# A change to a kernel

A Trainium2 kernel in Tile for eight cores. Each change is traced through the code before it is run; then its result is given, and at the end why.

## The reference

~~~python
import math
import jax, jax.numpy as jnp
from jax import lax
import numpy as np
D_MODEL = 1024
BATCH = 1
SEQ = 1024
DEPTH = 1
CHUNK = 64
Q_BLOCK = 128
SPARSE_Q_BLOCK = 64
D_MIX = D_MODEL
A_HEADS = 4
A_QK_DIM = 64
A_V_DIM = 2 * A_QK_DIM
A_WIDTH = A_HEADS * A_V_DIM
A_QK_WIDTH = A_HEADS * 2 * A_QK_DIM
B_HEADS = 8
B_HEAD_DIM = 64
B_WIDTH = B_HEADS * B_HEAD_DIM
IDX_HEADS = 4
IDX_DIM = 64
TOPK_MAX = 256
N_BUCKETS = 32
MAX_DISTANCE = 128
N_BIAS_HEADS = A_HEADS + B_HEADS
EPS = 1e-6
SPLIT_SIZES = (A_QK_WIDTH, A_QK_WIDTH, A_WIDTH, A_WIDTH,
               B_WIDTH, B_WIDTH, B_WIDTH, B_WIDTH,
               IDX_HEADS * IDX_DIM, IDX_DIM, IDX_HEADS)
D_IN_PROJ = sum(SPLIT_SIZES)
kernel_name = "hybrid_diffattn_dsa_streaming_block"
def rmsnorm(x, w):
    xf = x.astype(jnp.float32)
    y = xf * lax.rsqrt(jnp.mean(xf * xf, axis=-1, keepdims=True) + EPS)
    return (y * w.astype(jnp.float32)).astype(x.dtype)
def t5_bucket(rel):
    nb = N_BUCKETS // 2
    ret = jnp.where(rel > 0, nb, 0)
    n = jnp.abs(rel)
    max_exact = nb // 2
    nf = jnp.maximum(n, 1).astype(jnp.float32)
    large = max_exact + (jnp.log(nf / max_exact) / math.log(MAX_DISTANCE / max_exact)
                         * (nb - max_exact)).astype(jnp.int32)
    large = jnp.minimum(large, nb - 1)
    return ret + jnp.where(n < max_exact, n, large)
def diff_attention(q1, q2, k1, k2, v, lam, bias_table):
    B, S, H, dv = v.shape
    pos = jnp.arange(S, dtype=jnp.int32)
    scale = A_QK_DIM ** -0.5
    def block(i):
        start = i * Q_BLOCK
        qb1 = lax.dynamic_slice_in_dim(q1, start, Q_BLOCK, axis=1)
        qb2 = lax.dynamic_slice_in_dim(q2, start, Q_BLOCK, axis=1)
        qpos = start + jnp.arange(Q_BLOCK, dtype=jnp.int32)
        rel = pos[None, :] - qpos[:, None]
        bias = jnp.transpose(bias_table[t5_bucket(rel)], (2, 0, 1)).astype(jnp.float32)
        allowed = (pos[None, :] // CHUNK) <= (qpos[:, None] // CHUNK)
        def probs(qb, k):
            s = jnp.einsum('bqhd,bkhd->bhqk', qb, k).astype(jnp.float32) * scale + bias
            s = jnp.where(allowed, s, -jnp.inf)
            return jax.nn.softmax(s, axis=-1)
        p = probs(qb1, k1) - lam * probs(qb2, k2)
        return jnp.einsum('bhqk,bkhd->bqhd', p.astype(v.dtype), v)
    out = lax.map(block, jnp.arange(S // Q_BLOCK))
    return jnp.transpose(out, (1, 0, 2, 3, 4)).reshape(B, S, H, dv)
def dsa_attention(q, k, v, iq, ik, iw, bias_table, k_sel):
    B, S, H, D = v.shape
    pos = jnp.arange(S, dtype=jnp.int32)
    scale = D ** -0.5
    idx_scale = (IDX_HEADS ** -0.5) * (IDX_DIM ** -0.5)
    gather = jax.vmap(lambda kk, ss: kk[ss])
    def block(i):
        start = i * SPARSE_Q_BLOCK
        qb = lax.dynamic_slice_in_dim(q, start, SPARSE_Q_BLOCK, axis=1)
        iqb = lax.dynamic_slice_in_dim(iq, start, SPARSE_Q_BLOCK, axis=1)
        iwb = lax.dynamic_slice_in_dim(iw, start, SPARSE_Q_BLOCK, axis=1)
        qpos = start + jnp.arange(SPARSE_Q_BLOCK, dtype=jnp.int32)
        allowed = (pos[None, :] // CHUNK) <= (qpos[:, None] // CHUNK)
        idx_logits = jnp.einsum('bqhd,bkd->bqhk', iqb, ik).astype(jnp.float32)
        score = jnp.einsum('bqh,bqhk->bqk', iwb.astype(jnp.float32) * idx_scale,
                           jax.nn.relu(idx_logits))
        score = jnp.where(allowed[None], score, -jnp.inf)
        _, sel = lax.top_k(score, k_sel)
        valid = (sel // CHUNK) <= (qpos[None, :, None] // CHUNK)
        kg = gather(k, sel)
        vg = gather(v, sel)
        s = jnp.einsum('bqhd,bqkhd->bhqk', qb, kg).astype(jnp.float32) * scale
        rel = sel - qpos[None, :, None]
        bias = jnp.transpose(bias_table[t5_bucket(rel)], (0, 3, 1, 2)).astype(jnp.float32)
        s = jnp.where(valid[:, None], s + bias, -jnp.inf)
        p = jax.nn.softmax(s, axis=-1)
        return jnp.einsum('bhqk,bqkhd->bqhd', p.astype(v.dtype), vg)
    out = lax.map(block, jnp.arange(S // SPARSE_Q_BLOCK))
    return jnp.transpose(out, (1, 0, 2, 3, 4)).reshape(B, S, H, D)
def hybrid_layer(x, norm_w, w_in, w_out, lq1, lk1, lq2, lk2, subln_w, rel_bias, layer_idx):
    B, S, _ = x.shape
    h = rmsnorm(x, norm_w)
    proj = jnp.einsum('bsd,de->bse', h, w_in)
    split_at = np.cumsum(SPLIT_SIZES)[:-1].tolist()
    aq, ak, av, ag, bq, bk, bv, bg, iq, ik, iw = jnp.split(proj, split_at, axis=-1)
    aq = aq.reshape(B, S, A_HEADS, 2, A_QK_DIM)
    ak = ak.reshape(B, S, A_HEADS, 2, A_QK_DIM)
    av = av.reshape(B, S, A_HEADS, A_V_DIM)
    lambda_init = 0.8 - 0.6 * math.exp(-0.3 * layer_idx)
    lam = (jnp.exp(jnp.sum(lq1.astype(jnp.float32) * lk1.astype(jnp.float32)))
           - jnp.exp(jnp.sum(lq2.astype(jnp.float32) * lk2.astype(jnp.float32)))
           + lambda_init)
    ao = diff_attention(aq[..., 0, :], aq[..., 1, :], ak[..., 0, :], ak[..., 1, :], av,
                        lam, rel_bias[:, :A_HEADS])
    ao = rmsnorm(ao, subln_w) * (1.0 - lambda_init)
    ao = ao.reshape(B, S, A_WIDTH) * jax.nn.silu(ag)
    k_sel = min(TOPK_MAX, S // 4)
    bo = dsa_attention(bq.reshape(B, S, B_HEADS, B_HEAD_DIM),
                       bk.reshape(B, S, B_HEADS, B_HEAD_DIM),
                       bv.reshape(B, S, B_HEADS, B_HEAD_DIM),
                       iq.reshape(B, S, IDX_HEADS, IDX_DIM), ik, iw,
                       rel_bias[:, A_HEADS:], k_sel)
    bo = bo.reshape(B, S, B_WIDTH) * jax.nn.silu(bg)
    y = jnp.einsum('bse,ed->bsd', jnp.concatenate([ao, bo], axis=-1), w_out)
    return x + y
def setup_float32(seed: int = 0) -> dict:
    key = jax.random.key(0)
    ks = jax.random.split(key, 12)
    f32 = jnp.float32
    x = jax.random.normal(ks[0], (BATCH, SEQ, D_MODEL), f32)
    norm_w = 1.0 + 0.01 * jax.random.normal(ks[1], (DEPTH, D_MODEL), f32)
    w_in = jax.random.normal(ks[2], (DEPTH, D_MODEL, D_IN_PROJ), f32) * D_MODEL ** -0.5
    w_out = jax.random.normal(ks[3], (DEPTH, D_MIX, D_MODEL), f32) * D_MIX ** -0.5
    lambda_q1 = 0.1 * jax.random.normal(ks[4], (DEPTH, A_QK_DIM), f32)
    lambda_k1 = 0.1 * jax.random.normal(ks[5], (DEPTH, A_QK_DIM), f32)
    lambda_q2 = 0.1 * jax.random.normal(ks[6], (DEPTH, A_QK_DIM), f32)
    lambda_k2 = 0.1 * jax.random.normal(ks[7], (DEPTH, A_QK_DIM), f32)
    subln_w = 1.0 + 0.01 * jax.random.normal(ks[8], (DEPTH, A_V_DIM), f32)
    rel_bias = 0.5 * jax.random.normal(ks[9], (N_BUCKETS, N_BIAS_HEADS), f32)
    final_norm_w = 1.0 + 0.01 * jax.random.normal(ks[10], (D_MODEL,), f32)
    return {"x": x, "norm_w": norm_w, "w_in": w_in, "w_out": w_out,
            "lambda_q1": lambda_q1, "lambda_k1": lambda_k1,
            "lambda_q2": lambda_q2, "lambda_k2": lambda_k2,
            "subln_w": subln_w, "rel_bias": rel_bias, "final_norm_w": final_norm_w}
def reference_float32(x, norm_w, w_in, w_out, lambda_q1, lambda_k1, lambda_q2, lambda_k2,
              subln_w, rel_bias, final_norm_w):
    for l in range(DEPTH):
        x = hybrid_layer(x, norm_w[l], w_in[l], w_out[l], lambda_q1[l], lambda_k1[l],
                         lambda_q2[l], lambda_k2[l], subln_w[l], rel_bias, l)
    return rmsnorm(x, final_norm_w)
_drawn_inputs = setup_float32
def setup_float32(seed=0):
    import zlib
    import numpy as np
    out = dict(_drawn_inputs(seed))
    spreads = {}
    factors = {'norm_w': 6.452,
     'lambda_k1': 5.597,
     'lambda_q2': 5.953,
     'subln_w': 8.0,
     'final_norm_w': 5.843}
    for name, (base, spread) in spreads.items():
        noise = np.random.default_rng([zlib.crc32(name.encode()), seed]).standard_normal(out[name].shape)
        drawn = base * np.exp(spread * noise) if base else spread * noise
        out[name] = __import__('jax').numpy.asarray(drawn.astype(out[name].dtype))
    for name, factor in factors.items():
        out[name] = (out[name] * factor).astype(out[name].dtype)
    return out
def setup_inputs():
    return {k: jnp.asarray(v).astype(jnp.bfloat16) for k, v in setup_float32(0).items()}
def reference(**inputs):
    out = reference_float32(**{k: v.astype(jnp.float32) for k, v in inputs.items()})
    return jax.tree.map(lambda v: v.astype(jnp.bfloat16), out)
~~~

## The kernel

This version passes the check below. Lines that stand in the diff are not repeated here, as marked.

~~~python
from contextlib import ExitStack
import numpy as np
import ml_dtypes
import concourse.bass as bass
from concourse import mybir
from concourse.libnrt import PhysicalAddress
from concourse.replica_groups import get_dma_mask_from_physical, logical_to_physical_core_id
F32 = mybir.dt.float32
F16 = mybir.dt.float16
BF = mybir.dt.bfloat16
ACT = mybir.ActivationFunctionType
ALU = mybir.AluOpType
AX = mybir.AxisListType
GROUPS = [list(range(8))]
BUCKET_STEPS = [(-90, 14), (-63, 13), (-45, 12), (-31, 11), (-22, 10), (-15, 9), (-11, 8), (-7, 7), (-6, 6),
                (-5, 5), (-4, 4), (-3, 3), (-2, 2), (-1, 1), (0, 0), (1, 17), (2, 18), (3, 19), (4, 20), (5, 21),
                (6, 22), (7, 23), (8, 24), (12, 25), (16, 26), (23, 27), (32, 28), (46, 29), (64, 30), (91, 31)]
# ... lines 18 to 25 stand in the diff
    return {}
def _bucket_onehot():
    rel = np.arange(-255, 129)
    b = np.full(rel.shape, 15)
    for start, v in BUCKET_STEPS:
        b[rel >= start] = v
    e = np.zeros((32, rel.size), np.float32)
    e[b, np.arange(rel.size)] += 1.0
    e[15, :] -= 1.0
    return e.astype(ml_dtypes.bfloat16)
def _norm_ppf(q):
    from statistics import NormalDist
# ... lines 38 to 52 stand in the diff
    V, S, G, T, D = nc.vector, nc.scalar, nc.gpsimd, nc.tensor, nc.sync
    x, w_in, w_out = ins["x"], ins["w_in"], ins["w_out"]
    out = outs[0]
    eye = np.eye(128, dtype=np.float32)
    c_idh = nc.inline_tensor(np.concatenate([eye, eye[::-1]], 1).astype(np.float16), "c_idh")
    c_oneh = nc.inline_tensor(_bucket_onehot(), "c_oneh")
    c_row = nc.inline_tensor(_row_table(), "c_row")
    c_iota = nc.inline_tensor(np.broadcast_to(np.arange(1024, dtype=np.float16), (128, 1024)).copy(), "c_iota")
    bias_dram = nc.dram_tensor("bias_scratch", [12, 384], F16)
    pid_s = nc.sync.partition_id()
    pid_t = nc.tensor.partition_id()
    wv = w_in[0].rearrange("(k p) e -> p k e", p=128)
    with tc.sbuf_pool(name="per", bufs=1) as per, tc.sbuf_pool(name="wk", bufs=2) as wk, \
            tc.sbuf_pool(name="sm", bufs=4) as sm:
        early = ExitStack()
        ps = early.enter_context(tc.psum_pool(name="ps", bufs=2))
        pt = early.enter_context(tc.psum_pool(name="pt", bufs=2))
        po = early.enter_context(tc.psum_pool(name="po", bufs=2))
        def P(shape, dt, name, tag=None):
            return per.tile(shape, dt, name=name, tag=tag or name)
        xown = P([128, 1024], BF, "xown")
        D.dma_start(out=xown[:], in_=x[0][bass.ds(pid_s * 128, 128), :])
        nwb = P([128, 1024], BF, "nwb", "g_nwb")
        D.dma_start(out=nwb[:], in_=ins["norm_w"][0].partition_broadcast(128))
        idhx = P([128, 256], F16, "idhx")
        D.dma_start(out=idhx[:], in_=c_idh[:, :])
        idh, exh = idhx[:, 0:128], idhx[:, 128:256]
# ... lines 80 to 86 stand in the diff
        oneh = P([32, 384], BF, "oneh")
        D.dma_start(out=oneh[:], in_=c_oneh[:, :])
        relb = P([32, 12], BF, "relb")
        D.dma_start(out=relb[:], in_=ins["rel_bias"][:, :])
        wkq = P([128, 8, 256], BF, "wkq")
        for dst, off in ((0, OFF["bk"]), (64, OFF["ak"]), (128, OFF["bq"]), (192, OFF["aq"])):
# ... lines 93 to 100 stand in the diff
        S.copy(out=bsb[:], in_=pb[0:12, 0:384])
        D.dma_start(out=bias_dram[:, :], in_=bsb[:])
        junk = wk.tile([128, 1024], BF, name="junk")
        r_ = P([128, 1], F32, "r_")
        S.activation(out=junk[:], in_=xown[:], func=ACT.Square, accum_out=r_[:])
        V.tensor_scalar(out=r_[:], in0=r_[:], scalar1=1.0 / 1024, scalar2=1e-6, op0=ALU.mult, op1=ALU.add)
        G.tensor_tensor(out=r_[:], in0=r_[:], in1=mhalf[:, 0:1], op=ALU.pow)
        h32 = P([128, 1024], F32, "h32", "g_h32")
        hhi = P([128, 1024], F16, "hhi", "g_hhi")
        hlo = P([128, 1024], F16, "hlo", "g_hlo")
        hT = P([128, 8, 128], F16, "hT")
        lT = P([128, 8, 128], F16, "lT", "g_lT")
        tph = pt.tile([128, 8, 128], F16, name="tp", tag="t")
        tpl = pt.tile([128, 8, 128], F16, name="tp", tag="t")
        for n in range(2):
            sl = slice(n * 512, (n + 1) * 512)
            V.scalar_tensor_tensor(out=h32[:, sl], in0=xown[:, sl], scalar=r_[:], in1=nwb[:, sl], op0=ALU.mult, op1=ALU.mult)
            S.copy(out=hhi[:, sl], in_=h32[:, sl])
            for k in range(n * 4, n * 4 + 4):
                T.transpose(tph[:, k, :], hhi[:, k * 128:(k + 1) * 128], idh)
            V.tensor_tensor(out=hlo[:, sl], in0=h32[:, sl], in1=hhi[:, sl], op=ALU.subtract)
            V.tensor_copy(out=hT[:, n * 4:n * 4 + 4, :], in_=tph[:, n * 4:n * 4 + 4, :])
            for k in range(n * 4, n * 4 + 4):
                T.transpose(tpl[:, k, :], hlo[:, k * 128:(k + 1) * 128], idh)
            S.copy(out=lT[:, n * 4:n * 4 + 4, :], in_=tpl[:, n * 4:n * 4 + 4, :])
        kp = po.tile([128, 512], F32, name="o")
        for g, src in enumerate((hT, lT)):
            for k in range(8):
                T.matmul(kp[:, 0:68], lhsT=src[:, k, :], rhs=widx[:, k, 256:324], start=(g == 0 and k == 0), stop=(g == 1 and k == 7))
        khl = P([128, 128], F16, "khl")
        iw = P([128, 4], F32, "iw")
        S.copy(out=khl[:, 0:64], in_=kp[:, 0:64])
        V.tensor_tensor(out=khl[:, 64:128], in0=kp[:, 0:64], in1=khl[:, 0:64], op=ALU.subtract)
        V.tensor_copy(out=iw[:], in_=kp[:, 64:68])
        tpk = pt.tile([128, 8, 128], F16, name="tp", tag="t")
        T.transpose(tpk[:, 0, :], khl[:], idh)
        kidx = P([128, 128], F16, "kidx")
        V.tensor_copy(out=kidx[:], in_=tpk[:, 0, :])
        KA3 = P([128, 8, 128], F16, "KA")
        KA = KA3[:].rearrange("p r f -> p (r f)")
        hA, hB = P([128, 8, 512], F16, "hA"), P([128, 8, 512], F16, "hB")
        with tc.collective(replica_groups=GROUPS, shared_outs=[KA3[:], hA[:], hB[:]], sems=3) as cc:
            ra, rb, rc = cc.sems
            ib = cc.remote_dma_broadcast_einops(hA[:], hT[:, 0:4, :].rearrange("p k q -> p (k q)"), remote_sem=rb, repeat="R p f -> S p R f")
            ia = cc.remote_dma_broadcast_einops(KA3[:], kidx[:], remote_sem=ra, repeat="R p f -> S p R f")
            ic = cc.remote_dma_broadcast_einops(hB[:], hT[:, 4:8, :].rearrange("p k q -> p (k q)"), remote_sem=rc, repeat="R p f -> S p R f")
            cc.wait_inc(rb, ib, acquire=[hA[:]])
            cc.wait_inc(ra, ia, acquire=[KA3[:]])
            cc.wait_inc(rc, ic, acquire=[hB[:]])
        hv = [t_[:].rearrange("p r (k q) -> p r k q", k=4) for t_ in (hA, hB)]
        wo = P([128, 8, 1024], BF, "wo")
        wvg = P([128, 8, 320], BF, "wvg")
        G.tensor_copy(out=wvg[:, 0, 0:1], in_=hB[:, 0, 0:1])
        for dst, n, off in ((0, 128, (pid_s // 2) * 128 + OFF["av"]), (128, 64, pid_s * 64 + OFF["bv"]),
                            (192, 64, pid_s * 64 + OFF["ag"]), (256, 64, pid_s * 64 + OFF["bg"])):
            D.dma_start(out=wvg[:, :, dst:dst + n], in_=wv[:, :, bass.ds(off, n)])
        hank = P([128, 256], F16, "hank")
        src = bias_dram[bass.ds(pid_s // 2, 1), :]
        D.dma_start(out=hank[:], in_=bass.AP(src.tensor, src.offset, [[1, 128], [1, 256]]))
        G.memset(hank[64:128, 192:256], NEG)
        bd = bias_dram[:, :]
        hankB = P([128, 8, 256], F16, "hankB")
        D.dma_start(out=hankB[:], in_=bass.AP(bd.tensor, 4 * 384, [[1, 128], [384, 8], [1, 256]]))
        lamt = P([128, 4, 64], BF, "lamt")
        subw = P([128, 128], BF, "subw")
        fnw = P([128, 1024], BF, "fnw")
        G.tensor_copy(out=subw[:, 0:1], in_=hB[:, 0, 0:1])
        G.tensor_copy(out=fnw[:, 0:1], in_=hB[:, 0, 0:1])
        G.tensor_copy(out=wo[:, 0, 0:1], in_=hB[:, 0, 0:1])
        D.dma_start(out=subw[:], in_=ins["subln_w"][0].partition_broadcast(128))
        D.dma_start(out=wo[:], in_=w_out[0].rearrange("(k p) e -> p k e", p=128))
        D.dma_start(out=fnw[:], in_=ins["final_norm_w"][:].partition_broadcast(128))
        qp = po.tile([128, 512], F32, name="o")
        for g, src in enumerate((hT, lT)):
            for k in range(8):
                T.matmul(qp[:, 0:256], lhsT=src[:, k, :], rhs=widx[:, k, 0:256], start=(g == 0 and k == 0), stop=(g == 1 and k == 7))
        qd = P([128, 4, 128], F16, "qd")
        ql = P([128, 4, 64], F16, "ql")
        q3 = qp[:, 0:256].rearrange("p (h d) -> p h d", h=4)
        S.copy(out=qd[:, :, 0:64], in_=q3)
        S.copy(out=qd[:, :, 64:128], in_=q3)
        V.tensor_tensor(out=ql[:], in0=q3, in1=qd[:, :, 0:64], op=ALU.subtract)
        tpq = pt.tile([128, 8, 128], F16, name="tp", tag="t")
        for h in range(4):
            T.transpose(tpq[:, h, :], qd[:, h, :], idh)
            T.transpose(tpq[0:64, 4 + h, :], ql[:, h, :], idh)
        QA = P([128, 4, 128], F16, "QA")
        QB = P([64, 4, 128], F16, "QB")
        V.tensor_copy(out=QA[:], in_=tpq[:, 0:4, :])
        S.copy(out=QB[:], in_=tpq[0:64, 4:8, :])
        ext = P([128, 1], F32, "ext")
        V.scalar_tensor_tensor(out=ext[:], in0=khl[:, 0:1], scalar=0.0, in1=rowt[:, 0:1], op0=ALU.mult, op1=ALU.add)
        pen = P([128, 1024], F32, "pen")
        V.tensor_scalar(out=pen[:], in0=iota[:], scalar1=ext[:], scalar2=-1e30, op0=ALU.is_ge, op1=ALU.mult)
        alw = P([128, 1024], BF, "alw")
        V.tensor_scalar(out=alw[:], in0=iota[:], scalar1=ext[:], scalar2=None, op0=ALU.is_lt)
        sc = P([128, 1024], F32, "sc", "g_sc")
        eq = P([128, 1024], F16, "eq", "g_hhi")
        s1, s2 = P([128, 2], F32, "s1"), P([128, 2], F32, "s2")
        for n in range(2):
            sl = slice(n * 512, (n + 1) * 512)
            for h in range(4):
                lp = po.tile([128, 512], F32, name="o") if h % 2 else pt.tile([128, 512], F32, name="tp", tag="t")
                T.matmul(lp[:], lhsT=QA[:, h, :], rhs=KA[:, sl], start=True, stop=False)
                T.matmul(lp[:], lhsT=QB[:, h, :], rhs=KA[0:64, sl], start=False, stop=True)
                rl = wk.tile([128, 512], F32, name="rl", bufs=3)
                S.activation(out=rl[:], in_=lp[:], func=ACT.Relu)
                V.scalar_tensor_tensor(out=sc[:, sl], in0=rl[:], scalar=iw[:, h:h + 1], in1=(sc if h else pen)[:, sl], op0=ALU.mult, op1=ALU.add)
            scm = wk.tile([128, 512], F32, name="rl", bufs=3)
            V.scalar_tensor_tensor(out=scm[:], in0=sc[:, sl], scalar=1.0, in1=alw[:, sl], op0=ALU.mult, op1=ALU.mult, accum_out=s1[:, n:n + 1])
# ... lines 211 to 274 stand in the diff
            for n in range(2):
                for k in range(8):
                    T.matmul(pp[:, n * 512:(n + 1) * 512], lhsT=wkq[:, k, c0:c0 + 128], rhs=hv[k // 4][:, n * 4:n * 4 + 4, k % 4, :], start=(k == 0), stop=(k == 7))
            S.activation(out=dst[:], in_=pp[:], func=ACT.Copy, scale=sc_)
        kAll = P([64, 8, 1024], F16, "kAll", "g_kAll")
        qAll = P([64, 8, 128], F16, "qAll")
        with tc.collective(replica_groups=GROUPS, shared_outs=[kAll[:], qAll[:]], sems=2) as cc:
            ra, rb = cc.sems
            ia = cc.remote_dma_broadcast_einops(kAll[:], kT[0:64, :], remote_sem=ra, repeat="R p f -> S p R f")
            ib = cc.remote_dma_broadcast_einops(qAll[:], qT[0:64, :].rearrange("p (s f) -> p s f", s=8), remote_sem=rb, rearrange="R p S f -> S p R f")
            cc.wait_inc(ra, ia, acquire=[kAll[:]])
            cc.wait_inc(rb, ib, acquire=[qAll[:]])
        vv = P([128, 8, 128], F16, "vv")
        vB = P([128, 8, 64], F16, "vB")
        sendA = P([128, 8, 256], F16, "sendA")
        for u in range(4):
            pv = ps.tile([128, 1024], F32, name="s")
            p3 = pv[:].rearrange("p (a f) -> p a f", a=2)
            for i in range(2):
                for k in range(8):
                    T.matmul(p3[:, i, 0:320], lhsT=hv[k // 4][:, 2 * u + i, k % 4, :], rhs=wvg[:, k, :], start=(k == 0), stop=(k == 7))
            tt = slice(2 * u, 2 * u + 2)
            th = sm.tile([128, 2, 128], F16, name="th")
            S.activation(out=th[:], in_=p3[:, :, 192:320], func=ACT.Tanh, scale=0.5)
            S.copy(out=vv[:, tt, :], in_=p3[:, :, 0:128])
            S.copy(out=vB[:, tt, :], in_=p3[:, :, 128:192])
            V.scalar_tensor_tensor(out=sendA[:, tt, 128:256], in0=th[:], scalar=1.0, in1=p3[:, :, 192:320], op0=ALU.add, op1=ALU.mult)
        vAll = P([128, 8, 512], F16, "vAll")
        with tc.collective(replica_groups=GROUPS, shared_outs=[vAll[:]], sems=1) as cc:
# ... lines 304 to 310 stand in the diff
        G.tensor_tensor(out=lpr[:], in0=lamt[:, 0::2, :], in1=lamt[:, 1::2, :], op=ALU.mult)
        lsum = P([128, 2], F32, "lsum")
        V.tensor_reduce(out=lsum[:], in_=lpr[:], axis=AX.X, op=ALU.add)
        lexp = P([128, 2], F32, "lexp")
        S.activation(out=lexp[:], in_=lsum[:], func=ACT.Exp)
        nlam = P([128, 1], F32, "nlam")
        V.tensor_scalar(out=nlam[:], in0=lexp[:, 1:2], scalar1=lexp[:, 0:1], scalar2=-0.2, op0=ALU.subtract, op1=ALU.add)
        sw = P([128, 128], F32, "sw")
        G.tensor_scalar(out=sw[:], in0=subw[:], scalar1=0.4, scalar2=0.0, op0=ALU.mult, op1=ALU.add)
        early.close()
        late = ExitStack()
        ps = late.enter_context(tc.psum_pool(name="ps2", bufs=3))
        pt = late.enter_context(tc.psum_pool(name="pt2", bufs=2))
        for i in range(8):
            w = (i + 1) * 128
            sp = ps.tile([128, 1024], F32, name="s")
            b0 = max(0, (i - 1) * 128)
            for c0 in range(0, w, 512):
                c1 = min(w, c0 + 512)
                a0, a1 = max(b0, c0), min(w, c1)
                T.matmul(sp[:, c0:c1], lhsT=qT[64:128, i * 128:(i + 1) * 128], rhs=kT[64:128, c0:c1], start=True, stop=a1 <= a0)
                if a1 > a0:
                    h0 = a0 - (i - 1) * 128
                    T.matmul(sp[:, a0:a1], lhsT=exh, rhs=hank[:, h0:h0 + a1 - a0], start=False, stop=True)
            nm = sm.tile([128, 1], F32, name="nm")
            V.tensor_reduce(out=nm[:], in_=sp[:, 0:w], axis=AX.X, op=ALU.max, negate=True)
            pr = wk.tile([128, 1024], F16, name="pr")
            su = sm.tile([128, 1], F32, name="su")
            S.activation(out=pr[:, 0:w], in_=sp[:, 0:w], func=ACT.Exp, bias=nm[:], accum_out=su[:])
            rs = sm.tile([128, 1], F32, name="rs")
            V.reciprocal(out=rs[:], in_=su[:])
            tp = pt.tile([128, 8, 128], F16, name="tp", tag="t")
            for j in range(i + 1):
                T.transpose(tp[:, j, :], pr[:, j * 128:(j + 1) * 128], idh)
            pT = wk.tile([128, 8, 128], F16, name="pT")
            S.copy(out=pT[:, 0:i + 1, :], in_=tp[:, 0:i + 1, :])
            op = pt.tile([128, 512], F32, name="op", tag="t")
            for j in range(i + 1):
                T.matmul(op[:, 0:128], lhsT=pT[:, j, :], rhs=vv[:, j, :], start=(j == 0), stop=(j == i))
            S.activation(out=sendA[:, i, 0:128], in_=op[:, 0:128], func=ACT.Copy, scale=rs[:])
        recvA = P([128, 8, 256], F16, "recvA", "g_widx")
        with tc.collective(replica_groups=GROUPS, shared_outs=[recvA[:]], sems=1) as cc:
            (ra,) = cc.sems
            ia = cc.remote_dma_broadcast_einops(recvA[:], sendA[:], remote_sem=ra, rearrange="R p S f -> S p R f")
            cc.wait_inc(ra, ia, acquire=[recvA[:]])
        mixA, mixB = P([128, 4, 128], F16, "mixA"), P([128, 8, 64], F16, "mixB")
        mT = P([128, 8, 128], F16, "mT")
        ad, asq = P([128, 4, 128], F32, "ad", "g_lT"), P([128, 4, 128], F32, "asq", "g_nwb")
        ams, gs = P([128, 4], F32, "ams"), P([128, 4, 128], F32, "gs", "g_hhi")
        sps, nms, sus, rss, prs, tps, pTs, ops = ([None] * 8 for _ in range(8))
        yps = []
        def b_scores(h):
            sp = sps[h] = ps.tile([128, 1024], F32, name="s")
            for n in range(2):
                T.matmul(sp[:, n * 512:(n + 1) * 512], lhsT=qAll[:, h, :], rhs=kAll[:, h, n * 512:(n + 1) * 512], start=True, stop=False)
            for w_ in range(2):
                T.matmul(sp[:, bass.ds(((pid_t + 7 + w_) % 8) * 128, 128)], lhsT=exh, rhs=hankB[:, h, w_ * 128:(w_ + 1) * 128], start=False, stop=False)
        def b_mask(h):
            for n in range(2):
                T.matmul(sps[h][:, n * 512:(n + 1) * 512], lhsT=idh, rhs=msk[:, n * 512:(n + 1) * 512], start=False, stop=True)
        def b_max(h):
            nms[h] = sm.tile([128, 1], F32, name="nm")
            V.tensor_reduce(out=nms[h][:], in_=sps[h][:], axis=AX.X, op=ALU.max, negate=True)
        def b_exp(h):
            prs[h] = wk.tile([128, 1024], F16, name="pr")
            sus[h] = sm.tile([128, 1], F32, name="su")
            S.activation(out=prs[h][:], in_=sps[h][:], func=ACT.Exp, bias=nms[h][:], accum_out=sus[h][:])
        def b_transpose(h):
            tps[h] = pt.tile([128, 8, 128], F16, name="tp", tag="t")
            for j in range(8):
# ... lines 381 to 387 stand in the diff
                T.matmul(ops[h][:, 0:64], lhsT=pTs[h][:, j, :], rhs=vAll[:, h, j * 64:(j + 1) * 64], start=(j == 0), stop=(j == 7))
        def b_out(h):
            rs = sm.tile([128, 1], F32, name="rs")
            V.reciprocal(out=rs[:], in_=sus[h][:])
            if h < 4:
                V.tensor_scalar(out=mixB[:, h, :], in0=ops[h][:, 0:64], scalar1=rs[:], scalar2=None, op0=ALU.mult)
            else:
                V.scalar_tensor_tensor(out=mixB[:, h, :], in0=ops[h][:, 0:64], scalar=rs[:], in1=recvA[:, h, 192:256], op0=ALU.mult, op1=ALU.mult)
# ... lines 396 to 405 stand in the diff
        G.tensor_scalar(out=ad[:], in0=recvA[:, 1::2, 0:128], scalar1=nlam[:], scalar2=0.0, op0=ALU.mult, op1=ALU.add)
        G.tensor_tensor(out=ad[:], in0=ad[:], in1=recvA[:, 0::2, 0:128], op=ALU.add)
        G.tensor_tensor(out=asq[:], in0=ad[:], in1=ad[:], op=ALU.mult)
        for a in range(4):
            G.tensor_tensor(out=gs[:, a, :].rearrange("p (a b) -> p a b", a=2), in0=recvA[:, 2 * a:2 * a + 2, 128:192],
                            in1=sw[:].rearrange("p (a b) -> p a b", a=2), op=ALU.mult)
        def combine(step):
            if step == 1:
                V.tensor_reduce(out=ams[:], in_=asq[:], axis=AX.X, op=ALU.add)
                V.tensor_scalar(out=ams[:], in0=ams[:], scalar1=1.0 / 128, scalar2=1e-6, op0=ALU.mult, op1=ALU.add)
                G.tensor_tensor(out=ams[:], in0=ams[:], in1=mhalf[:, 0:4], op=ALU.pow)
# ... lines 417 to 432 stand in the diff
        ynr = P([128, 1], F32, "ynr")
        E_ = mybir.EngineType
        with tc.manual_schedule(engines={E_.PE, E_.DVE, E_.Activation}):
            for h in range(3):
                b_scores(h)
            for h in range(3):
                b_mask(h)
                b_max(h)
                if h < 2:
                    b_exp(h)
            b_transpose(0)
            for h in range(8):
                b_copy(h)
                if h + 2 < 8:
                    b_exp(h + 2)
                if h + 3 < 8:
# ... lines 449 to 463 stand in the diff
            for n in range(2):
                sl = slice(n * 512, (n + 1) * 512)
                junk = wk.tile([128, 1024], BF, name="junk")
                S.activation(out=junk[:, 0:512], in_=yp[:, sl], func=ACT.Square, accum_out=yss[:, n:n + 1])
                V.tensor_tensor(out=z[:, sl], in0=yp[:, sl], in1=fnw[:, sl], op=ALU.mult)
            V.tensor_scalar(out=ynr[:], in0=yss[:, 0:1], scalar1=yss[:, 1:2], scalar2=1.0 / 1024, op0=ALU.add, op1=ALU.mult)
            V.tensor_scalar(out=ynr[:], in0=ynr[:], scalar1=1e-6, scalar2=None, op0=ALU.add)
            G.tensor_tensor(out=ynr[:], in0=ynr[:], in1=mhalf[:, 0:1], op=ALU.pow)
            S.activation(out=yo[:, 512:1024], in_=z[:, 512:1024], func=ACT.Copy, scale=ynr[:])
            V.tensor_scalar(out=yo[:, 0:512], in0=z[:, 0:512], scalar1=ynr[:], scalar2=None, op0=ALU.mult)
        late.close()
        fin = P([128, 8, 1024], BF, "fin", "g_kAll")
        with tc.collective(replica_groups=GROUPS, shared_outs=[fin[:]], sems=2) as cc:
            ra, rb = cc.sems
            for arm in tc.SwitchCoreId([mybir.EngineType.Pool, mybir.EngineType.SP]):
                rank = arm.logical % 8
                node = arm.pa.node_id
                cores = [logical_to_physical_core_id(arm.logical - rank + r, node) for r in range(8)]
                masks = [get_dma_mask_from_physical(cores[r], cores[0]) for r in range(8)]
                near = [r for r in range(1, 8) if masks[r].bit_count() == 16]
                far = [r for r in range(1, 8) if r not in near]
                if rank:
                    root = PhysicalAddress.from_phys(cores[0], node_id=node)
                    cc.remote_dma(fin[:, rank, :], yo[:], remote_sem=ra if rank in near else rb, pid=root.pnc, routing_id=root.rid, dma_engine_mask=masks[rank])
                    continue
                cc.wait_entry_barrier(synchronizes=[fin[:]])
                D.dma_start(out=out[0, 0:128, :], in_=yo[:])
                for sem, ranks in ((ra, near), (rb, far)):
                    if ranks:
                        cc.wait_inc(sem, sum(masks[r].bit_count() for r in ranks), acquire=[fin[:, r, :] for r in ranks])
                    for r in ranks:
                        D.dma_start(out=out[0, r * 128:(r + 1) * 128, :], in_=fin[:, r, :])
~~~

## The check

Each version is built for the chip and then run in the instruction-level simulator with its race detector on. The run must end, and the outputs must be finite and agree with the reference within bounds. A version can fail by a data race, a semaphore race, a deadlock, NaN or inf, wrong values, a read of memory that it has not written, or a refusal by the build. The simulator fills memory that was never written with NaN and refuses most reads of bytes that still belong to an earlier tile. Tile gives a tile its slot at its first write; tiles of one tag take their slots in the order in which the code first writes them, while other ready work may be reordered; a deadlock over slots is found when the kernel is built. The race detector takes semaphore waits and drains, with what follows from them, as order. Queue order serves between TensorE's matmuls and transposes, except in the row-tile case below; on another engine it does not order a compute instruction's write after an earlier compute instruction's read, whatever the distance. It also counts as data races, when nothing orders them, two engines on one PSUM bank and 32-partition quadrant, reads included; two matmuls from different row tiles of one tiling mode into one bank and quadrant; and two Pool instructions in which different Q7 cores both read or both write the same 16 partitions, the cores being counted from each operand's start partition. A wait on an engine's compute instruction covers its earlier compute instructions. Most reads of SBUF or PSUM bytes last written under another tensor's name are refused, padding included.

## Change 1, to the kernel above

~~~diff
--- before.py
+++ after.py
@@ -18,8 +18,6 @@
 NEG = -60000.0
 OFF = dict(aq=0, ak=512, av=1024, ag=1536, bq=2048, bk=2560, bv=3072, bg=3584, idx=4096)
 ROUNDS = 8
-Z0 = 0.6
-OUTER = 33.0
 SHR = 2.0 ** -40
 TIE = 1e-30
 def input_shard_spec():
@@ -38,15 +36,28 @@
     return NormalDist().inv_cdf(q)
 def _row_table():
     R = ROUNDS
-    tab = np.zeros((8, 128, 4 + 2 * R), np.float32)
+    ulp = 2.0 ** -16
+    steps = [65540]
+    for _ in range(R):
+        steps.append(-(-steps[-1] // 3))
+    steps = steps[1:] + steps[-1:]
+    tab = np.zeros((8, 128, 8 + 4 * R), np.float32)
     for c in range(8):
         for p in range(128):
             ext = c * 128 + 64 + (64 if p >= 64 else 0)
-            q = 1.0 - 256.0 / ext if ext > 256 else 0.02
-            tab[c, p, 0:3] = (ext, 1.0 / ext, _norm_ppf(min(max(q, 0.02), 0.98)) - Z0)
+            if ext > 256:
+                f = 256.0 / ext
+                a, b = 1.01 * np.sqrt(f / (1 - f)), 1.01 * np.sqrt((1 - f) / f)
+                m = min(max(_norm_ppf(1 - f), -a), b)
+            else:
+                a, b, m = 17.0, 0.5, -16.0
+            lo = -int(np.ceil((a + m) / (a + b) * 65536)) - 1
+            tab[c, p, 0:7] = (ext, -1.0 / ext, -(1 + 2e-6) / ext, 1.0 / (a + b), -m / (a + b),
+                              (lo + steps[0]) * ulp + ulp / 4, (lo + 2 * steps[0]) * ulp + ulp / 4)
     for r in range(R):
-        tab[:, :, 4 + 2 * r] = 3.0 ** -r
-        tab[:, :, 5 + 2 * r] = 3.0 ** -r * (-2.0 / 3 if r < R - 1 else 0.01)
+        tab[:, :, 8 + 4 * r:10 + 4 * r] = steps[r] * ulp
+        for j in range(2):
+            tab[:, :, 10 + 4 * r + j] = (j + 1) * (steps[r + 1] - steps[r]) * ulp
     return tab
 def kernel(tc, ins, outs):
     nc = tc.nc
@@ -80,7 +91,7 @@
         widx = P([128, 8, 324], BF, "widx", "g_widx")
         D.dma_start(out=widx[:, :, 256:324], in_=wv[:, :, 4352:4420])
         D.dma_start(out=widx[:, :, 0:256], in_=wv[:, :, 4096:4352])
-        rowt = P([128, 4 + 2 * ROUNDS], F32, "rowt")
+        rowt = P([128, 8 + 4 * ROUNDS], F32, "rowt")
         D.dma_start(out=rowt[:], in_=c_row[bass.ds(pid_s, 1), :, :].rearrange("o p f -> (o p) f"))
         iota = P([128, 1024], F16, "iota")
         D.dma_start(out=iota[:], in_=c_iota[:, :])
@@ -93,8 +104,6 @@
             D.dma_start(out=wkq[:, :, dst:dst + 64], in_=wv[:, :, bass.ds(pid_s * 64 + off, 64)])
         mhalf = P([128, 8], F32, "mhalf")
         G.memset(mhalf[:], -0.5)
-        half = P([128, 1], F32, "half")
-        G.memset(half[:], 0.5)
         pb = po.tile([128, 512], F32, name="o")
         T.matmul(pb[0:12, 0:384], lhsT=relb[:], rhs=oneh[:], start=True, stop=True)
         bsb = P([12, 384], F16, "bsb")
@@ -211,64 +220,64 @@
             junk = wk.tile([128, 1024], BF, name="junk")
             S.activation(out=junk[:, 0:512], in_=scm[:], func=ACT.Square, accum_out=s2[:, n:n + 1])
             (V if n else G).tensor_scalar(out=eq[:, sl], in0=sc[:, sl], scalar1=0.0, scalar2=None, op0=ALU.is_equal)
-        mu, sg_ = P([128, 1], F32, "mu"), P([128, 1], F32, "sg_")
-        m2 = P([128, 1], F32, "m2")
-        G.tensor_scalar(out=mu[:], in0=s1[:, 0:1], scalar1=s1[:, 1:2], scalar2=rowt[:, 1:2], op0=ALU.add, op1=ALU.mult)
-        G.tensor_tensor(out=m2[:], in0=mu[:], in1=mu[:], op=ALU.mult)
-        G.tensor_scalar(out=sg_[:], in0=s2[:, 0:1], scalar1=s2[:, 1:2], scalar2=rowt[:, 1:2], op0=ALU.add, op1=ALU.mult)
-        G.tensor_scalar(out=sg_[:], in0=sg_[:], scalar1=m2[:], scalar2=1e-30, op0=ALU.subtract, op1=ALU.max)
-        G.tensor_tensor(out=sg_[:], in0=sg_[:], in1=half[:], op=ALU.pow)
-        cj = P([128, 1024], BF, "cj")
+        mu, ve, isd, off = (P([128, 1], F32, n_) for n_ in ("mu", "ve", "isd", "off"))
+        V.tensor_scalar(out=mu[:], in0=s1[:, 0:1], scalar1=s1[:, 1:2], scalar2=rowt[:, 1:2], op0=ALU.add, op1=ALU.mult)
+        V.tensor_scalar(out=ve[:], in0=s2[:, 0:1], scalar1=s2[:, 1:2], scalar2=rowt[:, 2:3], op0=ALU.add, op1=ALU.mult)
+        V.scalar_tensor_tensor(out=ve[:], in0=mu[:], scalar=mu[:], in1=ve[:], op0=ALU.mult, op1=ALU.add)
+        V.tensor_scalar(out=ve[:], in0=ve[:], scalar1=-1.0, scalar2=1e-30, op0=ALU.mult, op1=ALU.max)
+        G.tensor_tensor(out=isd[:], in0=ve[:], in1=mhalf[:, 0:1], op=ALU.pow)
+        V.tensor_scalar(out=isd[:], in0=isd[:], scalar1=rowt[:, 3:4], scalar2=None, op0=ALU.mult)
+        V.scalar_tensor_tensor(out=off[:], in0=mu[:], scalar=isd[:], in1=rowt[:, 4:5], op0=ALU.mult, op1=ALU.add)
+        u = P([128, 1024], F16, "u")
+        V.tensor_scalar(out=u[:, 0:576], in0=sc[:, 0:576], scalar1=isd[:], scalar2=off[:], op0=ALU.mult, op1=ALU.add)
+        S.activation(out=u[:, 576:1024], in_=sc[:, 576:1024], func=ACT.Identity, scale=isd[:], bias=off[:])
+        cj = P([128, 1024], F16, "cj")
         zr = P([128, 1024], F16, "zr", "g_hlo")
-        V.tensor_tensor_scan(out=zr[:], data0=eq[:], data1=eq[:], initial=0.0, op0=ALU.add, op1=ALU.bypass)
         low = P([128, 1024], F32, "low", "g_h32")
         scp = P([128, 1024], F32, "scp")
-        G.tensor_scalar(out=low[:], in0=zr[:], scalar1=-TIE, scalar2=0.0, op0=ALU.mult, op1=ALU.add)
-        G.tensor_scalar(out=scp[:], in0=sc[:], scalar1=SHR, scalar2=0.0, op0=ALU.mult, op1=ALU.add)
-        G.tensor_tensor(out=scp[:], in0=scp[:], in1=low[:], op=ALU.add)
-        lo, t1, t2, w3, nb = (P([128, 1], F32, n_) for n_ in ("lo", "t1", "t2", "w3", "nb"))
-        b1, d_ = P([128, 1], F32, "b1"), P([128, 1], F32, "d_")
-        cc2, bb, kk, tq = (P([128, 2], F32, n_) for n_ in ("cc2", "bb", "kk", "tq"))
+        cc2, bb, tp_, tq = (P([128, 2], F32, n_) for n_ in ("cc2", "bb", "tp_", "tq"))
+        kk, nb, hi = P([128, 2], F32, "kk"), P([128, 1], F32, "nb"), P([128, 1], F32, "hi")
         G.memset(kk[:, 0:1], 768.0)
         G.memset(kk[:, 1:2], 512.0)
-        wt = P([128, 2 * ROUNDS], F32, "wt")
-        V.scalar_tensor_tensor(out=t1[:], in0=sg_[:], scalar=rowt[:, 2:3], in1=mu[:], op0=ALU.mult, op1=ALU.add)
-        V.scalar_tensor_tensor(out=t2[:], in0=sg_[:], scalar=2 * Z0, in1=t1[:], op0=ALU.mult, op1=ALU.add)
-        V.scalar_tensor_tensor(out=lo[:], in0=sg_[:], scalar=-OUTER, in1=t1[:], op0=ALU.mult, op1=ALU.add)
-        def probe(x1, x2):
-            V.tensor_scalar(out=cj[:], in0=sc[:], scalar1=x1, scalar2=None, op0=ALU.is_lt, op1=ALU.add, accum_out=cc2[:, 0:1])
+        def scan(q):
+            sl = slice(q * 256, (q + 1) * 256)
+            V.tensor_tensor_scan(out=zr[:, sl], data0=eq[:, sl], data1=eq[:, sl], initial=zr[:, q * 256 - 1:q * 256] if q else 0.0,
+                                 op0=ALU.add, op1=ALU.bypass)
+        tc_ = rowt[:, 5:7]
+        for r in range(ROUNDS):
+            V.tensor_scalar(out=cj[:], in0=u[:], scalar1=tc_[:, 0:1], scalar2=None, op0=ALU.is_lt, op1=ALU.add, accum_out=cc2[:, 0:1])
             jk = wk.tile([128, 1024], BF, name="junk")
-            S.activation(out=jk[:], in_=sc[:], func=ACT.Sign, bias=x2, scale=-1.0, accum_out=cc2[:, 1:2])
-        probe(t1[:], t2[:])
-        V.tensor_tensor(out=bb[:], in0=cc2[:], in1=kk[:], op=ALU.is_le)
-        V.tensor_tensor(out=d_[:], in0=bb[:, 0:1], in1=bb[:, 1:2], op=ALU.subtract)
-        V.tensor_scalar(out=b1[:], in0=bb[:, 0:1], scalar1=OUTER, scalar2=None, op0=ALU.mult)
-        V.tensor_scalar(out=w3[:], in0=d_[:], scalar1=(2 * Z0 - OUTER) / 3, scalar2=OUTER / 3, op0=ALU.mult, op1=ALU.add)
-        V.scalar_tensor_tensor(out=b1[:], in0=bb[:, 1:2], scalar=2 * Z0, in1=b1[:], op0=ALU.mult, op1=ALU.add)
-        V.tensor_scalar(out=wt[:], in0=rowt[:, 4:4 + 2 * ROUNDS], scalar1=w3[:], scalar2=sg_[:], op0=ALU.mult, op1=ALU.mult)
-        V.scalar_tensor_tensor(out=lo[:], in0=b1[:], scalar=sg_[:], in1=lo[:], op0=ALU.mult, op1=ALU.add)
-        V.tensor_tensor(out=t1[:], in0=lo[:], in1=wt[:, 0:1], op=ALU.add)
-        for r in range(ROUNDS):
-            V.tensor_scalar(out=tq[:], in0=wt[:, 2 * r:2 * r + 2], scalar1=t1[:], scalar2=None, op0=ALU.add)
-            probe(t1[:], tq[:, 0:1])
+            S.activation(out=jk[:], in_=u[:], func=ACT.Sign, bias=tc_[:, 1:2], scale=-1.0, accum_out=cc2[:, 1:2])
+            G.tensor_tensor(out=tp_[:], in0=tc_, in1=rowt[:, 10 + 4 * r:12 + 4 * r], op=ALU.add)
+            if 1 <= r < 5:
+                scan(r - 1)
             V.scalar_tensor_tensor(out=bb[:], in0=cc2[:], scalar=1.0, in1=kk[:], op0=ALU.mult, op1=ALU.is_le, accum_out=nb[:])
-            V.scalar_tensor_tensor(out=t1[:], in0=nb[:], scalar=wt[:, 2 * r:2 * r + 1], in1=tq[:, 1:2], op0=ALU.mult, op1=ALU.add)
+            V.scalar_tensor_tensor(out=tq[:], in0=rowt[:, 8 + 4 * r:10 + 4 * r], scalar=nb[:], in1=tp_[:], op0=ALU.mult, op1=ALU.add)
+            tc_ = tq[:]
+            if r == 0:
+                G.tensor_scalar(out=scp[:], in0=sc[:], scalar1=SHR, scalar2=0.0, op0=ALU.mult, op1=ALU.add)
+            if r == 4:
+                G.tensor_scalar(out=low[:], in0=zr[:], scalar1=-TIE, scalar2=0.0, op0=ALU.mult, op1=ALU.add)
+                G.tensor_tensor(out=scp[:], in0=scp[:], in1=low[:], op=ALU.add)
+        jk = wk.tile([128, 1024], BF, name="junk")
         chi = P([128, 1], F32, "chi")
-        V.tensor_scalar(out=cj[:], in0=sc[:], scalar1=t1[:], scalar2=None, op0=ALU.is_ge, op1=ALU.add, accum_out=chi[:])
-        V.scalar_tensor_tensor(out=low[:], in0=cj[:], scalar=-1.0, in1=scp[:], op0=ALU.mult, op1=ALU.add)
+        S.activation(out=jk[:], in_=u[:], func=ACT.Sign, bias=tq[:, 0:1], scale=-1.0, accum_out=chi[:])
+        V.scalar_tensor_tensor(out=low[:], in0=u[:], scalar=tq[:, 0:1], in1=scp[:], op0=ALU.is_ge, op1=ALU.subtract, reverse1=True)
         need, nd, ex = P([128, 1], F32, "need"), P([128, 1], F32, "nd"), P([128, 1], F32, "ex")
-        V.tensor_scalar(out=need[:], in0=chi[:], scalar1=-1.0, scalar2=255.0, op0=ALU.mult, op1=ALU.add)
+        V.tensor_scalar(out=need[:], in0=chi[:], scalar1=0.5, scalar2=-257.0, op0=ALU.mult, op1=ALU.add)
+        V.tensor_scalar(out=nd[:], in0=need[:], scalar1=7.0, scalar2=0.0, op0=ALU.min, op1=ALU.max)
+        V.tensor_tensor(out=ex[:], in0=nd[:], in1=need[:], op=ALU.subtract)
+        V.tensor_scalar(out=ex[:], in0=ex[:], scalar1=TIE, scalar2=None, op0=ALU.mult)
         m8 = P([128, 8], F32, "m8")
         V.max(out=m8[:], in_=low[:])
-        V.tensor_scalar(out=nd[:], in0=need[:], scalar1=7.0, scalar2=None, op0=ALU.min)
-        V.tensor_tensor(out=ex[:], in0=nd[:], in1=need[:], op=ALU.subtract)
-        V.tensor_scalar(out=ex[:], in0=ex[:], scalar1=TIE, scalar2=None, op0=ALU.mult)
         sel8 = P([128, 8], F32, "sel8")
         thr = P([128, 1], F32, "thr")
         V.scalar_tensor_tensor(out=sel8[:], in0=iota[:, 0:8], scalar=nd[:], in1=m8[:], op0=ALU.is_equal, op1=ALU.mult, accum_out=thr[:])
         V.tensor_scalar(out=thr[:], in0=thr[:], scalar1=ex[:], scalar2=-1e17, op0=ALU.add, op1=ALU.max)
         msk = P([128, 1024], BF, "msk")
-        V.tensor_scalar(out=msk[:], in0=scp[:], scalar1=thr[:], scalar2=NEG, op0=ALU.is_lt, op1=ALU.mult)
+        for n in range(2):
+            sl = slice(n * 512, (n + 1) * 512)
+            V.tensor_scalar(out=msk[:, sl], in0=scp[:, sl], scalar1=thr[:], scalar2=NEG, op0=ALU.is_lt, op1=ALU.mult)
         qT, kT = P([128, 1024], F16, "qT"), P([128, 1024], F16, "kT")
         for dst, c0, sc_ in ((kT, 0, 1.0), (qT, 128, 0.125)):
             pp = ps.tile([128, 1024], F32, name="s")
@@ -304,7 +313,7 @@
             (ra,) = cc.sems
             ia = cc.remote_dma_broadcast_einops(vAll[:], vB[:].rearrange("p t f -> p (t f)"), remote_sem=ra, repeat="R p f -> S p R f")
             cc.wait_inc(ra, ia, acquire=[vAll[:]])
-        G.tensor_copy(out=lamt[:, :, 0:1], in_=wt[:, 0:4].unsqueeze(2))
+        G.tensor_copy(out=lamt[:, :, 0:1], in_=tq[:, 0:1].unsqueeze(2).to_broadcast([128, 4, 1]))
         for i, nme in enumerate(("lambda_q1", "lambda_k1", "lambda_q2", "lambda_k2")):
             D.dma_start(out=lamt[:, i, :], in_=ins[nme][0].partition_broadcast(128))
         lpr = P([128, 2, 64], F32, "lpr")
@@ -381,7 +390,7 @@
                 T.transpose(tps[h][:, j, :], prs[h][:, j * 128:(j + 1) * 128], idh)
         def b_copy(h):
             pTs[h] = wk.tile([128, 8, 128], F16, name="pT")
-            (V.tensor_copy if h == 7 else S.copy)(out=pTs[h][:], in_=tps[h][:])
+            (V.tensor_copy if h in (2, 5, 6, 7) else S.copy)(out=pTs[h][:], in_=tps[h][:])
         def b_values(h):
             ops[h] = pt.tile([128, 512], F32, name="op", tag="t")
             for j in range(8):
@@ -396,10 +405,12 @@
         def project(n, k):
             for k_ in k:
                 T.matmul(yps[0][:, n * 512:(n + 1) * 512], lhsT=mT[:, k_, :], rhs=wo[:, k_, n * 512:(n + 1) * 512], start=False, stop=(k_ == 7))
-        def turn(src, k0, n, scale):
-            t_ = pt.tile([128, 8, 128], F16, name="tp", tag="t")
+        def turn(src, k0, n):
+            t_ = ps.tile([128, 8, 128], F16, name="s")
             for j in range(n):
                 T.transpose(t_[:, j, :], src[:, j * 128:(j + 1) * 128], idh)
+            return t_
+        def turned(t_, k0, n, scale):
             S.activation(out=mT[:, k0:k0 + n, :], in_=t_[:, 0:n, :], func=ACT.Copy, scale=scale)
         mixBf = mixB[:].rearrange("p a b -> p (a b)")
         mixAf = mixA[:].rearrange("p a b -> p (a b)")
@@ -417,16 +428,6 @@
                 G.tensor_tensor(out=gs[:], in0=gs[:], in1=ad[:], op=ALU.mult)
             if step == 3:
                 V.tensor_tensor(out=mixA[:], in0=gs[:], in1=ams[:].unsqueeze(2).to_broadcast([128, 4, 128]), op=ALU.mult)
-            if step == 4:
-                turn(mixAf, 0, 4, 1.0)
-                V.tensor_tensor(out=mixB[:, 0:4, :], in0=mixB[:, 0:4, :], in1=recvA[:, 0:4, 192:256], op=ALU.mult)
-                yps.append(ps.tile([128, 1024], F32, name="s"))
-            if step in (5, 6):
-                n = step - 5
-                T.matmul(yps[0][:, n * 512:(n + 1) * 512], lhsT=idh, rhs=xown[:, n * 512:(n + 1) * 512], start=True, stop=False)
-                project(n, range(0, 4))
-            if step == 5:
-                turn(mixBf, 4, 2, 0.5)
         yss = P([128, 2], F32, "yss")
         z = P([128, 1024], F32, "z", "g_sc")
         yo = P([128, 1024], BF, "yo", "g_hlo")
@@ -449,15 +450,30 @@
                     b_scores(h + 3)
                     b_mask(h + 3)
                     b_max(h + 3)
+                if h == 5:
+                    yps.append(ps.tile([128, 1024], F32, name="s"))
+                    for n in range(2):
+                        T.matmul(yps[0][:, n * 512:(n + 1) * 512], lhsT=idh, rhs=xown[:, n * 512:(n + 1) * 512], start=True, stop=False)
+                if h in (6, 7):
+                    project(h - 6, range(0, 4))
                 if h == 7:
-                    for n in range(2):
-                        project(n, range(4, 6))
+                    project(0, range(4, 6))
                 b_values(h)
                 b_out(h)
                 if h + 1 < 8:
                     b_transpose(h + 1)
                 combine(h)
-            turn(mixBf[:, 256:512], 6, 2, 0.5)
+                if h == 4:
+                    V.tensor_tensor(out=mixB[:, 0:4, :], in0=mixB[:, 0:4, :], in1=recvA[:, 0:4, 192:256], op=ALU.mult)
+                if h == 5:
+                    tA = turn(mixAf, 0, 4)
+                    turned(tA, 0, 4, 1.0)
+                if h == 6:
+                    tB = turn(mixBf, 4, 2)
+                    turned(tB, 4, 2, 0.5)
+            project(1, range(4, 6))
+            tB = turn(mixBf[:, 256:512], 6, 2)
+            turned(tB, 6, 2, 0.5)
             for n in range(2):
                 project(n, range(6, 8))
             yp = yps[0]
~~~

### Trace

1. The hunks, in order.
 - Constants: `Z0` and `OUTER` are removed.
 - `_row_table`: 8+4*8 = 40 columns, with new meanings for columns 1 to 6 and four step columns per round.
 - `rowt` grows to 40 F32 columns.
 - `half` is removed.
 - Search: new tiles `ve`, `isd`, `off`, `u` (F16), `tp_` and `hi`. `cj` becomes F16, the scan is cut into four, and `msk` is written in halves. `wt`, `lo`, `t1` and others go.
 - `lamt` seed: reads `tq` in place of `wt`.
 - `b_copy`: DVE for h in (2, 5, 6, 7).
 - `turn` takes its tile from `ps` tag "s", and `turned` does the copy.
 - `combine`: steps 4 to 6 are removed and re-placed in the h loop.

2. Table. `steps` starts from 65540; dividing by three with ceiling gives 21847, 7283, 2428, 810, 270, 90, 30, 10, and then 10 is repeated. Round r reads columns 8+4r to 11+4r; the last, r = 7, reads 36 to 39, inside 40. The first probes are columns 5:7, that is lo+21847 and lo+43694 in units of 2^-16, plus a quarter.

3. Does the update keep the bracket? `tq` = steps[r]*nb + tc_ + (j+1)*(steps[r+1]-steps[r]). At r = 0 with nb = 1, probe 0 becomes lo+21847+21847-14564 = lo+29130, which is (lo+21847)+7283. Probe 1 becomes lo+43694+21847-29128 = lo+36413, which is (lo+21847)+2*7283. At r = 7 the difference is 0, so `tq[:,0:1]` is the upper end of the last bracket. This is sound.

4. Counts. `cc2[:,0]` counts u < t against 768. `cc2[:,1]` is 2*less-1024 against 512, the same test. `need` = 0.5*chi-257 = less-769 = 255-(number at or above), which agrees with the removed `255 - chi`. An exact u == t gives Sign 0 and half a count. The quarter-ulp offset avoids that where |u| is at least 2^-7 or so; nearer zero F16 is finer and a rare row could meet it.

5. Statistics. Column 1 is -1/ext, so `mu` holds minus the mean; `ve` becomes mu²-E[x²], and the -1.0 with max 1e-30 gives a positive variance. `isd` = var^-0.5/(a+b), and `off` = -mean*isd - m/(a+b). Each operand is a [128,1] F32 tile or column, and nothing in PSUM is given to Pool.

6. What goes into `u`? It is F16, written by `V.tensor_scalar(out=u[:, 0:576], in0=sc[:, 0:576], scalar1=isd[:], scalar2=off[:]...)` and by `S.activation(out=u[:, 576:1024]...)`. For disallowed keys `sc` starts from `pen`: `scalar2=-1e30, op0=ALU.is_ge, op1=ALU.mult`. On core 0, row 0, ext = 64, so columns 64 to 1023 hold about -1e30. The statistics avoid them, because `scm` multiplies by `alw`, which is 0 there.

7. Numbers. With ext = 64, 1/(a+b) = 1/17.5 = 0.057. For a score spread near 1, `isd` is about 0.06 and the fp32 result about -6e28. The largest finite F16 is 65504, so a spread near 5e22 would be needed to bring it into range. The store converts to -inf in both halves: on DVE for columns 64 to 575, on ACT for 576 to 1023. On core 7 rows under 64 have ext = 960, so they too mask columns 960 to 1023.

8. Is there a line that clamps it? The max in `ve` bounds the variance from below only; no min or max stands between `sc` and `u`. The old probes read `sc` in F32, where -1e30 is finite, and `NEG = -60000.0` also stays inside F16. The -inf is new with this change.

9. Does it corrupt values? -inf < t is true, Sign(+inf) should be 1, and `is_ge` gives 0. `low` takes `scp`, about -9e17, and `thr` is floored at -1e17. So the selection and the output would be unaffected; the fault is an inf on the way. The Trainium skill does not say that an F16 store saturates.

10. `reverse1=True` makes `low` = scp-(u>=hi), the same as cj*-1+scp before. Scans run at r = 1 to 4 over columns 0, 256, 512 and 768; `initial` reads column q*256-1, written by the previous scan. An F16 pointer scalar is allowed: the Trainium skill's page on DVE scalar operands says they are read at their own dtype. `low` from `zr` is formed at r = 4, after scan(3). The tile `hi` is never written or read.

11. PSUM slots: "s" has 3 slots of two banks, "t" has 2 of one, eight banks in all. Scores 0, 1, 2 fill "s". Scores 3 follows exp 0, and scores 7 at h = 4 follows exp 4 from h = 2. `yps` at h = 5 takes the slot of scores 5 (exp at h = 3), `tA` that of scores 6 (exp at h = 4), `tB` that of scores 7 (exp at h = 5). The last `tB` takes a free slot after `turned(tA)`. No cycle.

12. Projection. `mT[:,0:4]` is written at h = 5 and read at h = 6 and 7; `mT[:,4:6]` is written at h = 6, read at h = 7 and after the loop. `mixB[:,0:4]` is scaled at h = 4 before its turn at h = 6. Each bank of `yps` opens once with the xown matmul and closes at k_ = 7. DVE `b_copy(2)` waits on transpose 2, whose exp was issued at h = 0, so no wait loops. The `lamt` broadcast is [128,4,1] on both sides.

13. The search arithmetic, slots and projection hold. The one certain departure is -inf in `u` on every core, met before the first probe. Its effect on the output appears nil, so the forecast depends on the finite check reaching intermediate tiles. An inf on the way is forecast as the first failure, with a pass as the main alternative.

Verdict before the run: it produces NaN or inf (chance of passing: 42 in 100).

### Result

The version produced NaN or inf.

~~~text
concourse.bass_interp.WorkerFailure: Worker process crashed during simulation: 1 (exit code 1), 2 (exit code 1), 4 (exit code 1)
Worker 1 raised bass_rust.NonfiniteError: u_356 has 118784 nonfinite elements, 90.625%
(The other workers' errors are in this exception's `raised`, and on stderr.)
~~~

## Trying a fix

Steps 6 to 8 found it: `u_356` is `u`. Its 118784 nonfinite elements are 64*960 + 64*896, the masked columns of `c = 0`. The affine result needs a lower bound while still F32, because the F16 store itself overflows; `low` is free until r = 4.

~~~diff
--- before.py
+++ after.py
@@ -230,9 +230,10 @@
         V.scalar_tensor_tensor(out=off[:], in0=mu[:], scalar=isd[:], in1=rowt[:, 4:5], op0=ALU.mult, op1=ALU.add)
         u = P([128, 1024], F16, "u")
-        V.tensor_scalar(out=u[:, 0:576], in0=sc[:, 0:576], scalar1=isd[:], scalar2=off[:], op0=ALU.mult, op1=ALU.add)
-        S.activation(out=u[:, 576:1024], in_=sc[:, 576:1024], func=ACT.Identity, scale=isd[:], bias=off[:])
+        low = P([128, 1024], F32, "low", "g_h32")
+        V.tensor_scalar(out=low[:, 0:576], in0=sc[:, 0:576], scalar1=isd[:], scalar2=off[:], op0=ALU.mult, op1=ALU.add)
+        S.activation(out=low[:, 576:1024], in_=sc[:, 576:1024], func=ACT.Identity, scale=isd[:], bias=off[:])
+        V.tensor_scalar(out=u[:], in0=low[:], scalar1=-4.0, scalar2=None, op0=ALU.max)
         cj = P([128, 1024], F16, "cj")
         zr = P([128, 1024], F16, "zr", "g_hlo")
-        low = P([128, 1024], F32, "low", "g_h32")
         scp = P([128, 1024], F32, "scp")
         cc2, bb, tp_, tq = (P([128, 2], F32, n_) for n_ in ("cc2", "bb", "tp_", "tq"))
~~~

About -1e30 times `isd` is finite in F32 for any ordinary spread, and the max stores masked keys as -4, below every probe, since the brackets start near -1 or above. Counts and `is_ge` stay as intended, and no space is added because `low` keeps its slot and is rewritten later. The remaining risk is a fault in the search or the reordered tail that the crash hid; it looks modest. Chance of passing: 77 in 100.

The patched version passed the check.

The pass confirms that bounding the affine result in F32 removes the infinity, and that the search and the reordered tail pass the check with it; the patched version was not run on a chip. The patch cures the fault and keeps F16 `u` and its probes. It gives up the direct stores from two engines: one more DVE pass over 1024 columns now waits for both halves.

## Why change 1 failed

The rule that decides the case comes from the check and the message: the simulator can refuse a non-finite element in an intermediate tile, not only in the output. Before the change the probes read `sc` itself in F32, where -1e30 is finite, so no narrow copy of the masked scores existed. On a chip nothing printed shows harm: `low` and `msk` take their values from the finite `scp`.

The trace in hindsight. The forecast was right, for the real cause. Steps 6 to 8 decided it. One figure in step 7 is false: "a spread near 5e22 would be needed"; 1e30/17.5/65504 gives about 8.7e23. The conclusion does not depend on it. The table steps, bracket update, counts and slot order recount correctly, and the patched version passed with all of them unchanged.

The result settles the doubt in step 13: the check does reach intermediate tiles, and the F16 store did not saturate in the simulator. Step 9's "Sign(+inf) should be 1" was a guess and stays not run, since masked keys are finite in the patched version. The count takes in the ACT half of the row too.

To carry over. When a change copies masked scores into a narrower float, carry the mask constant through the scale and compare it with that dtype's largest finite value, since the simulator refuses an intermediate infinity even where later comparisons would absorb it.
